# A change to a kernel

A Trainium2 kernel in Tile for eight cores. Each change is traced through the code before it is run; then its result is given, and at the end why.

## The inputs

From the reference program:

~~~python
D_MODEL = 1024
BATCH = 1
SEQ = 512
DEPTH = 1
CHUNK = 64
N_META = 16
META_PAD = CHUNK - N_META
Q_BLOCK = 128
FOX_HEADS = 8
FOX_HEAD_DIM = 64
FOX_WIDTH = FOX_HEADS * FOX_HEAD_DIM
GDN_HEADS = 8
GDN_HEAD_DIM = 64
GDN_WIDTH = GDN_HEADS * GDN_HEAD_DIM
GDN_CONV = 4
D_FF = 2816
FFN_CONV = 3
IN_SPLITS = (3 * FOX_WIDTH, FOX_HEADS, 3 * GDN_WIDTH, GDN_WIDTH, GDN_HEADS, GDN_HEADS, 2 * D_MODEL)
IN_WIDTH = 3 * FOX_WIDTH + FOX_HEADS + 4 * GDN_WIDTH + 2 * GDN_HEADS + 2 * D_MODEL
RMS_EPS = 1e-6
NEG_INF = -1e30
kernel_name = "hybrid_fox_gdn_convffn_meta"
_first_inputs = setup_float32
_narrow_inputs = setup_float32
~~~

The reference program's inputs, by name, type and shape, before any split over the cores:

~~~text
x: bfloat16 [1, 512, 1024]
meta_tokens: bfloat16 [16, 1024]
w_in: bfloat16 [1, 1024, 5656]
fgt_bias: bfloat16 [1, 8]
gdn_conv_w: bfloat16 [1, 4, 1536]
gdn_a_log: bfloat16 [1, 8]
gdn_dt_bias: bfloat16 [1, 8]
gdn_norm_w: bfloat16 [1, 64]
gate_bias: bfloat16 [1, 2048]
w_branch_fox: bfloat16 [1, 512, 1024]
w_branch_gdn: bfloat16 [1, 512, 1024]
w_out: bfloat16 [1, 1024, 1024]
norm_mix_w: bfloat16 [1, 1024]
norm_ffn_w: bfloat16 [1, 1024]
ffn_w_up: bfloat16 [1, 1024, 5632]
ffn_conv_w: bfloat16 [1, 3, 5632]
ffn_conv_b: bfloat16 [1, 5632]
ffn_w_down: bfloat16 [1, 2816, 1024]
norm_final_w: bfloat16 [1024]
~~~

## The kernel

This version passes the check below.

~~~python
import numpy as np
import ml_dtypes
from concourse import mybir
import concourse.bass as bass
BF = mybir.dt.bfloat16
F = mybir.dt.float32
AF = mybir.ActivationFunctionType
OP = mybir.AluOpType
GROUPS = [list(range(8))]
EPS = 1e-6
NEG = -1e30
P = 106
NB = 5
T = P * NB
HALF = [(0, 3), (3, 2)]
KA = 6
LEVELS = (2, 4, 8, 16, 32, 64)
def input_shard_spec():
    return {}
def _consts():
    i = np.arange(128)
    p, f = i[:, None], i[None, :]
    ident = (p == f).astype(np.float32)
    blocks = [np.where(f > p, NEG, 0.0),
              np.where(f < p, NEG, 0.0),
              -(((p % 2 == 0) & (f == p + 1)).astype(np.float32))]
    for b in LEVELS:
        m = (((p // b) % 2 == 1) & (f // b == p // b - 1)).astype(np.float32)
        blocks.append(-m.T)
    eye = np.zeros((128, 448))
    eye[0:32, 96:128] = np.eye(32)
    eye[32:64, 320:352] = np.eye(32)
    blocks.append(eye)
    cb = np.concatenate(blocks, 1).astype(ml_dtypes.bfloat16)
    triu = (p <= f).astype(np.float32)
    stril = (p > f).astype(np.float32)
    quad = (p % 32 == f % 32).astype(np.float32)
    cf = np.concatenate([triu, stril, quad], 1).astype(ml_dtypes.bfloat16)
    return ident.astype(ml_dtypes.bfloat16), cb, cf
def kernel(tc, ins, outs, dbg=None):
    nc = tc.nc
    out = outs[0]
    V, S, G, PE, SP = nc.vector, nc.scalar, nc.gpsimd, nc.tensor, nc.sync
    ci_np, cb_np, cf_np = _consts()
    ci_d = nc.inline_tensor(ci_np, name="ci_tab")
    cb_d = nc.inline_tensor(cb_np, name="cb_tab")
    cf_d = nc.inline_tensor(cf_np, name="cf_tab")
    pid = SP.partition_id()
    with tc.sbuf_pool(name="sb", bufs=1) as sb, tc.sbuf_pool(name="wk", bufs=2) as wk, \
            tc.psum_pool(name="pp", bufs=6) as pp, tc.psum_pool(name="pq", bufs=1) as pq:
        def ps(shape, dt=F, name="ps"):
            return pp.tile(shape, dt, tag="ps", name=name)
        def mm(o, l, r, start=True, stop=True):
            PE.matmul(o, l, r, start=start, stop=stop, skip_group_check=True)
        x = ins["x"][0]
        meta = ins["meta_tokens"]
        w_in = ins["w_in"][0]
        identb_t = sb.tile([128, 128], BF, name="identb")
        cb = sb.tile([128, cb_np.shape[1]], BF, name="cb")
        cfb = sb.tile([128, 384], BF, name="cfb")
        identf_t = sb.tile([128, 128], F, name="identf")
        cf = sb.tile([128, 384], F, name="cf")
        S.dma_start(out=identb_t[:], in_=ci_d[:, :])
        junkA = sb.tile([128, 1024], BF, name="junkA")
        wz = sb.tile([128, 128], BF, name="wz")
        V.memset(wz[:], 0.0)
        xt = [sb.tile([P, 1024], BF, name=f"xt{b}") for b in range(NB)]
        V.memset(xt[4][96:P, :], 0.0)
        SP.dma_start(out=xt[0][0:16], in_=meta[:, :])
        SP.dma_start(out=xt[0][16:P], in_=x[0:90, :])
        for b in range(1, NB):
            n = min(P, 528 - b * P)
            SP.dma_start(out=xt[b][0:n], in_=x[b * P - 16:b * P - 16 + n, :])
        prowm = sb.tile([8, 128], BF, name="prowm")
        S.dma_start(out=prowm[:], in_=ins["norm_mix_w"][0].rearrange("(k p) -> k p", p=128))
        prow = sb.tile([32, 192], BF, name="prow")
        V.memset(prow[:], 0.0)
        def wload(name, cols):
            n = sum(c[1] for c in cols)
            t = sb.tile([128, 8, n], BF, name=name)
            o = 0
            for off, c in cols:
                SP.dma_start(out=t[:, :, o:o + c], in_=w_in[:, bass.ds(off, c)].rearrange("(k p) c -> p k c", p=128))
                o += c
            return t
        w_gqk = wload("w_gqk", [(pid * 64 + 1544, 64), (pid * 64 + 1544 + 512, 64)])
        w_nat = wload("w_nat", [(pid + 3592, 1), (pid + 3600, 1), (pid + 1536, 1), (pid * 64 + 3080, 64), (pid * 64 + 1024, 64)])
        hs = sb.tile([128, 4], BF, name="hs")
        V.memset(hs[:], 0.0)
        SP.dma_start(out=prow[0:4, :].rearrange("t (i c) -> t i c", i=3), in_=ins["gdn_conv_w"][0].rearrange("t (i c) -> t i c", i=3)[:, :, bass.ds(pid * 64, 64)])
        w_vq = wload("w_vq", [(pid * 64 + 1544 + 1024, 64), (pid * 64, 64)])
        SP.dma_start(out=hs[:, 2:3], in_=ins["gdn_dt_bias"][:, bass.ds(pid, 1)].partition_broadcast(128))
        SP.dma_start(out=hs[:, 3:4], in_=ins["gdn_a_log"][:, bass.ds(pid, 1)].partition_broadcast(128))
        SP.dma_start(out=hs[:, 0:1], in_=ins["fgt_bias"][:, bass.ds(pid, 1)].partition_broadcast(128))
        SP.dma_start(out=cfb[:], in_=cf_d[:, :])
        SP.dma_start(out=cb[:], in_=cb_d[:, :])
        w_fk = wload("w_fk", [(pid * 64 + 512, 64)])
        nw = sb.tile([128, 64], BF, name="nw")
        SP.dma_start(out=nw[:], in_=ins["gdn_norm_w"][0:1, :].partition_broadcast(128))
        xown = sb.tile([66, 1024], BF, name="xown")
        for hf in range(2):
            SP.dma_start(out=xown[hf * 32:hf * 32 + 32], in_=x[bass.ds(pid * 32 + hf * 256, 32), :])
        SP.dma_start(out=xown[64:66], in_=meta[14:16, :])
        SP.dma_start(out=prow[8:16, 0:128], in_=ins["norm_ffn_w"][0].rearrange("(k p) -> k p", p=128))
        SP.dma_start(out=prow[16:32, 0:128], in_=ins["gate_bias"][0].rearrange("(k p) -> k p", p=128))
        w_gate = [[sb.tile([128, 4, 1024], BF, name=f"w_gate{i}{kh}", tag=f"big{2 * i + kh}") for kh in range(2)] for i in range(2)]
        for i in range(2):
            for k in range(0, 8, 2):
                SP.dma_start(out=w_gate[i][k // 4][:, k % 4:k % 4 + 2], in_=w_in[k * 128:(k + 2) * 128, 3608 + 1024 * i:4632 + 1024 * i].rearrange("(k p) c -> p k c", p=128))
        w_br = []
        for nm in ("w_branch_fox", "w_branch_gdn"):
            t = sb.tile([128, 4, 1024], BF, name=nm)
            SP.dma_start(out=t[:], in_=ins[nm][0].rearrange("(p e) c -> p e c", e=4))
            w_br.append(t)
        w_o = [sb.tile([128, 4, 1024], BF, name=f"w_o{kh}") for kh in range(2)]
        for k in range(0, 8, 2):
            SP.dma_start(out=w_o[k // 4][:, k % 4:k % 4 + 2], in_=ins["w_out"][0][k * 128:(k + 2) * 128].rearrange("(k p) c -> p k c", p=128))
        w_up = [sb.tile([128, 8, 352], BF, name=f"w_up{g}") for g in range(2)]
        for g in range(2):
            for k in range(0, 8, 4):
                SP.dma_start(out=w_up[g][:, k:k + 4], in_=ins["ffn_w_up"][0][k * 128:(k + 4) * 128, bass.ds(pid * 352 + g * 2816, 352)].rearrange("(k p) c -> p k c", p=128))
        KR = [128, 128, 96]
        prow2 = sb.tile([24, 128], BF, name="prow2")
        V.memset(prow2[:], 0.0)
        fw, fb = ins["ffn_conv_w"][0], ins["ffn_conv_b"]
        for g in range(2):
            for k in range(3):
                r0 = g * 12 + k * 4
                SP.dma_start(out=prow2[r0:r0 + 3, 0:KR[k]], in_=fw[:, bass.ds(pid * 352 + g * 2816 + k * 128, KR[k])])
                SP.dma_start(out=prow2[r0 + 3:r0 + 4, 0:KR[k]], in_=fb[:, bass.ds(pid * 352 + g * 2816 + k * 128, KR[k])])
        w_dn = sb.tile([128, 3, 1024], BF, name="w_dn")
        SP.dma_start(out=w_dn[:, 0:2], in_=ins["ffn_w_down"][0][bass.ds(pid * 352, 256), :].rearrange("(k p) c -> p k c", p=128))
        SP.dma_start(out=w_dn[0:96, 2], in_=ins["ffn_w_down"][0][bass.ds(pid * 352 + 256, 96), :])
        wfb = sb.tile([128, 256], BF, name="wfb")
        nf = ins["norm_final_w"].rearrange("(c n) -> c n", c=4)
        for q in range(4):
            SP.dma_start(out=wfb[q * 32:(q + 1) * 32], in_=nf[q:q + 1, :].partition_broadcast(32))
        identb = identb_t[:]
        foxm = cb[:, 0:128]
        maskT = cb[:, 128:256]
        m1T = cb[:, 256:384]
        mT = [cb[:, 384 + 128 * i:512 + 128 * i] for i in range(6)]
        esel = cb[0:64, 1152:1600]
        V.tensor_copy(identf_t[:], identb)
        identf = identf_t[:]
        triu = cf[:, 0:128]
        stril = cf[:, 128:256]
        quadm = cf[:, 256:384]
        onesf = sb.tile([128, 128], F, name="onesf")
        V.memset(onesf[:], 1.0)
        onesb = sb.tile([128, 1], BF, name="onesb")
        V.memset(onesb[:], 1.0)
        nhalf = sb.tile([128, 8], F, name="nhalf")
        V.memset(nhalf[:], -0.5)
        phalf = sb.tile([128, 8], F, name="phalf")
        V.memset(phalf[:], 0.5)
        cst = sb.tile([128, 4], F, name="cst")
        V.memset(cst[:, 1:2], 1.0)
        junkV = sb.tile([128, 1024], BF, name="junkV")
        hTa = [sb.tile([128, KA, n * P], BF, name=f"hTa{h}") for h, (b0, n) in enumerate(HALF)]
        hTb = [sb.tile([128, 8 - KA, n * P], BF, name=f"hTb{h}") for h, (b0, n) in enumerate(HALF)]
        def hTk(h, k):
            return hTa[h][:, k] if k < KA else hTb[h][:, k - KA]
        ss = [sb.tile([P, n], F, name=f"ss{h}") for h, (b0, n) in enumerate(HALF)]
        rstd = [sb.tile([P, n], F, name=f"rstd{h}") for h, (b0, n) in enumerate(HALF)]
        rbc = [sb.tile([128, n * P], F, name=f"rbc{h}") for h, (b0, n) in enumerate(HALF)]
        mixw_t = sb.tile([128, 8], F, name="mixw")
        mixw = mixw_t[:]
        def mixload():
            ptm = ps([128, 8], BF, "ptm")
            PE.transpose(ptm[:], prowm[:], identb[0:8, 0:8])
            V.tensor_copy(mixw_t[:], ptm[:])
        def blk(h, j):
            b = HALF[h][0] + j
            p = ps([128, KA, P], BF, "xT")
            p2 = ps([128, 8 - KA, P], BF, "xT2")
            for k in range(8):
                PE.transpose(p[:, k] if k < KA else p2[:, k - KA], xt[b][:, k * 128:(k + 1) * 128], identb[0:P, 0:P])
            V.tensor_tensor(hTa[h][:, :, j * P:(j + 1) * P], p[:, 0:KA], mixw[:, 0:KA].unsqueeze(2).to_broadcast([128, KA, P]), OP.mult)
            for k in range(KA, 8):
                S.activation(hTb[h][:, k - KA, j * P:(j + 1) * P], p2[:, k - KA], AF.Copy, scale=mixw[:, k:k + 1])
        def sqs(h, j):
            b = HALF[h][0] + j
            acc = ss[h][:, j:j + 1]
            if b % 2 == 0:
                S.activation(junkA[0:P, :], xt[b][:], AF.Square, accum_out=acc)
            else:
                V.tensor_tensor_reduce(junkV[0:P, :], xt[b][:], xt[b][:], 1.0, 0.0, OP.mult, OP.add, acc)
        def stat(h):
            n = HALF[h][1]
            V.tensor_scalar(ss[h][:], ss[h][:], 1.0 / 1024, EPS, OP.mult, OP.add)
            G.tensor_tensor(rstd[h][:], ss[h][:], nhalf[0:P, 0:n], OP.pow)
        def rbcs(h):
            n = HALF[h][1]
            pr = ps([128, n * P], F, "pr")
            for j in range(n):
                mm(pr[:, j * P:(j + 1) * P], rstd[h][:, j:j + 1].to_broadcast([P, 128]), identf[0:P, 0:P])
            S.copy(rbc[h][:], pr[:])
        def proj(w, h, M, lo=0):
            n = HALF[h][1] * P
            p = ps([128, n], F, "proj")
            for k in range(8):
                mm(p[lo:lo + M], w[:, k, :], hTk(h, k), start=k == 0, stop=k == 7)
            return p
        uqk = [sb.tile([128, 3 + n * P], BF, name=f"uqk{h}") for h, (b0, n) in enumerate(HALF)]
        uvq = [sb.tile([128, 3 + n * P], BF, name=f"uvq{h}") for h, (b0, n) in enumerate(HALF)]
        V.memset(uqk[0][:, 0:3], 0.0)
        V.memset(uvq[0][:, 0:3], 0.0)
        def evac(u, h, p):
            n = HALF[h][1] * P
            V.tensor_tensor(u[h][:, 3:3 + n], p[:], rbc[h][:], OP.mult)
            if h == 0:
                V.tensor_copy(u[1][:, 0:3], u[0][:, 3 * P:3 * P + 3])
        nall = sb.tile([P, NB, 131], F, name="nall")
        znat = nall[:, :, 3:67]
        vnat = sb.tile([P, NB, 64], BF, name="vnat")
        fba = nall
        def nat(h):
            b0, n = HALF[h]
            for j in range(n):
                b = b0 + j
                p = ps([P, 131], F, "nat")
                for k in range(8):
                    mm(p[:], hTk(h, k)[:, j * P:(j + 1) * P], w_nat[:, k, :], start=k == 0, stop=k == 7)
                V.tensor_scalar(nall[:, b], p[:], rstd[h][:, j:j + 1], None, OP.mult)
        hsf = sb.tile([128, 4], F, name="hsf")
        y = sb.tile([P, NB, 2], F, name="y")
        e1 = sb.tile([P, NB, 2], F, name="e1")
        A_ = sb.tile([128, 1], F, name="A_")
        beta = sb.tile([P, NB], F, name="beta")
        sp = sb.tile([P, NB, 2], F, name="sp")
        g = sb.tile([P, NB], F, name="g")
        spf = sb.tile([P, NB], F, name="spf")
        def soft():
            V.tensor_scalar(y[:, :, 0], fba[:, :, 2], hsf[0:P, 0:1], -1.0, OP.add, OP.mult)
            V.tensor_scalar(y[:, :, 1], fba[:, :, 1], hsf[0:P, 2:3], None, OP.add)
            S.activation(e1[:], y[:], AF.Abs)
            S.activation(e1[:], e1[:], AF.Exp, scale=-1.0)
            S.activation(A_[:], hsf[:, 3:4], AF.Exp)
            S.activation(beta[:], fba[:, :, 0], AF.Tanh, scale=0.5)
            S.activation(e1[:], e1[:], AF.Ln, bias=cst[0:P, 1:2])
        def soft1():
            V.scalar_tensor_tensor(sp[:], y[:], 0.0, e1[:], OP.max, OP.add)
            V.tensor_scalar(g[:], sp[:, :, 1], A_[0:P], -1.0, OP.mult, OP.mult)
            for h, (b0, n) in enumerate(HALF):
                V.tensor_tensor(gl_[h][:], stril[0:P, 0:P].unsqueeze(1).to_broadcast([P, n, P]),
                                g[:, b0:b0 + n].unsqueeze(2).to_broadcast([P, n, P]), OP.mult)
            G.tensor_scalar(beta[:], beta[:], 0.5, 0.5, OP.mult, OP.add)
            G.tensor_copy(spf[:], sp[:, :, 0])
        pgs = []
        def decay_mm():
            pg = ps([P, 2, NB], F, "pg")
            mm(pg[:, 0], triu[0:P, 0:P], g[:])
            mm(pg[:, 1], onesf[0:P, 0:P], g[:])
            pgs.append(pg)
        ge = sb.tile([P, 3, NB], F, name="ge")
        e = sb.tile([P, 3, NB], F, name="e")
        def decay():
            pg = pgs[0]
            V.tensor_copy(ge[:, 0], pg[:, 0])
            V.tensor_copy(ge[:, 2], pg[:, 1])
            V.tensor_tensor(ge[:, 1], ge[:, 2], ge[:, 0], OP.subtract)
            S.activation(e[:], ge[:], AF.Exp)
        DT = [sb.tile([P, n, P], F, name=f"DT{h}") for h, (b0, n) in enumerate(HALF)]
        gl_ = [sb.tile([P, n, P], F, name=f"gl{h}") for h, (b0, n) in enumerate(HALF)]
        def dts(h):
            b0, n = HALF[h]
            W = ps([P, n, P], F, "W")
            mm(W[:], identb[0:P, 0:P], maskT[0:P, 0:P].unsqueeze(1).to_broadcast([P, n, P]), True, False)
            for i in range(n):
                mm(W[:, i], gl_[h][:, i], triu[0:P, 0:P], False, i == n - 1)
            return lambda: S.activation(DT[h][:], W[:], AF.Exp)
        par = sb.tile([128, 8], F, name="par")
        cdq = [sb.tile([128, 128], BF, name=f"cdq{j}") for j in range(4)]
        cdv = [sb.tile([64, 64], BF, name=f"cdv{j}") for j in range(4)]
        def cwts():
            pt = ps([128, 2, 4], BF, "pt")
            PE.transpose(pt[:, 0], prow[0:4, 0:128], identb[0:4, 0:4])
            PE.transpose(pt[0:64, 1], prow[0:4, 128:192], identb[0:4, 0:4])
            V.tensor_copy(par[:, 0:4], pt[:, 0])
            V.tensor_copy(par[0:64, 4:8], pt[0:64, 1])
            for j in range(4):
                V.tensor_scalar(cdq[j][:], identb, par[:, j:j + 1], None, OP.mult)
            for j in range(4):
                S.activation(cdv[j][:], identb[0:64, 0:64], AF.Copy, scale=par[0:64, 4 + j:5 + j])
        kvT = [sb.tile([128, n * P], BF, name=f"kvT{h}") for h, (b0, n) in enumerate(HALF)]
        qT = [sb.tile([64, n * P], BF, name=f"qT{h}") for h, (b0, n) in enumerate(HALF)]
        sqk = [sb.tile([64, n * P], BF, name=f"sqk{h}") for h, (b0, n) in enumerate(HALF)]
        sqq = [sb.tile([64, n * P], BF, name=f"sqq{h}") for h, (b0, n) in enumerate(HALF)]
        def conv(h, kv):
            n = HALF[h][1] * P
            if kv:
                p = ps([128, n], F, "conv")
                for j in range(4):
                    mm(p[0:64], cdq[j][:, 64:128], uqk[h][:, j:j + n], j == 0, j == 3)
                for j in range(4):
                    mm(p[64:128], cdv[j][:], uvq[h][0:64, j:j + n], j == 0, j == 3)
                d, M = kvT[h], 128
            else:
                p = ps([64, n], F, "convq")
                for j in range(4):
                    mm(p[:], cdq[j][:, 0:64], uqk[h][:, j:j + n], j == 0, j == 3)
                d, M = qT[h], 64
            th = wk.tile([128, 3 * P], F, name="th")
            def fin_():
                S.activation(th[0:M, 0:n], p[:], AF.Tanh, scale=0.5)
                V.scalar_tensor_tensor(d[:], th[0:M, 0:n], 1.0, p[:], OP.add, OP.mult)
                if kv:
                    V.tensor_tensor(sqk[h][:], d[0:64], d[0:64], OP.mult)
                else:
                    S.activation(sqq[h][:], d[0:64], AF.Square)
            return fin_
        zs = sb.tile([P, NB, 64], F, name="zs")
        nwf = sb.tile([128, 64], F, name="nwf")
        dd = [dict(), dict()]
        def gdn(h):
            b0, n = HALF[h]
            r = dd[h]
            def t_(shape, dt, name):
                return sb.tile(shape, dt, name=f"{name}_{h}")
            def ck(t, i):
                return t[:, i * P:(i + 1) * P]
            def bcm(m):
                return m[0:P, 0:P].unsqueeze(1).to_broadcast([P, n, P])
            css = ps([P, 2, 4], F, "css")
            for i in range(n):
                mm(css[:, 0, i:i + 1], ck(sqk[h], i), onesb[0:64, :])
            KK = ps([P, n, P], F, "KK")
            for i in range(n):
                kk = ck(kvT[h], i)[0:64]
                mm(KK[:, i], kk, kk)
            c = t_([P, n], F, "c")
            kn = t_([P, n], F, "kn")
            V.tensor_scalar(kn[:], css[:, 0, 0:n], 4e-6, None, OP.add)
            V.reciprocal(c[:], kn[:])
            V.tensor_tensor(c[:], c[:], beta[:, b0:b0 + n], OP.mult)
            yield
            NT = t_([P, n, P], BF, "NT")
            for i in range(n):
                V.scalar_tensor_tensor(NT[:, i], KK[:, i], c[:, i:i + 1], DT[h][:, i], OP.mult, OP.mult)
            pn = ps([P, n, 128], BF, "pn")
            for i in range(n):
                PE.transpose(pn[:, i], ck(kvT[h], i), identb)
            U = wk.tile([P, n, P], BF, name=f"U{h}")
            V.tensor_tensor(U[:], NT[:], bcm(m1T), OP.mult)
            V.tensor_tensor(U[:], U[:], bcm(identb), OP.add)
            NmT = []
            for li in range(6):
                t = t_([P, n, P], BF, f"NmT{li}")
                (V if li < 2 else G).tensor_tensor(t[:], NT[:], bcm(mT[li]), OP.mult)
                NmT.append(t)
            G.tensor_tensor(kn[:], kn[:], phalf[0:P, 0:n], OP.pow)
            yield
            pT0 = ps([P, n, P], BF, "pT0")
            for i in range(n):
                PE.transpose(pT0[:, i], U[:, i], identb[0:P, 0:P])
            Tt = wk.tile([P, n, P], BF, name=f"T{h}")
            S.copy(Tt[:], pT0[:])
            yield
            kvn = t_([P, n, 128], BF, "kvn")
            S.copy(kvn[:], pn[:])
            for li in range(6):
                pX = ps([P, n, P], F, "pX")
                for i in range(n):
                    mm(pX[:, i], NmT[li][:, i], Tt[:, i])
                X = wk.tile([P, n, P], BF, name=f"X{h}")
                if h == 0:
                    V.tensor_copy(X[:], pX[:])
                else:
                    S.copy(X[:], pX[:])
                yield
                last = li == 5
                pU = ps([P, n, P], F, "pU")
                for i in range(n):
                    mm(pU[:, i], X[:, i], U[:, i])
                if not last:
                    pT = ps([P, n, P], F, "pT")
                    mm(pT[:], identb[0:P, 0:P], Tt[:], True, False)
                    for i in range(n):
                        mm(pT[:, i], U[:, i], X[:, i], False, i == n - 1)
                    Tt = wk.tile([P, n, P], BF, name=f"T{h}")
                    S.copy(Tt[:], pT[:])
                Un = wk.tile([P, n, P], BF, name=f"U{h}")
                V.tensor_tensor(Un[:], pU[:], U[:], OP.add)
                U = Un
                if li == 0:
                    rhs = t_([P, n, 128], BF, "rhs")
                    kt = t_([P, n, 64], BF, "kt")
                    ce = t_([P, 3, n], F, "ce")
                    V.tensor_scalar(ce[:, 0], kn[:], 0.5, None, OP.mult)
                    V.tensor_scalar(ce[:, 1], e[:, 0, b0:b0 + n], -1.0, None, OP.mult)
                    V.tensor_tensor(ce[:, 2], c[:], e[:, 1, b0:b0 + n], OP.mult)
                    def bce(i):
                        return ce[:, i].unsqueeze(2).to_broadcast([P, n, 64])
                    G.tensor_tensor(rhs[:, :, 0:64], kvn[:, :, 64:128], bce(0), OP.mult)
                    G.tensor_tensor(rhs[:, :, 64:128], kvn[:, :, 0:64], bce(1), OP.mult)
                    G.tensor_tensor(kt[:], kvn[:, :, 0:64], bce(2), OP.mult)
                if li == 3:
                    KQ = ps([P, n, P], F, "KQ")
                    for i in range(n):
                        mm(KQ[:, i], ck(kvT[h], i)[0:64], ck(qT[h], i))
                    AT = t_([P, n, P], BF, "AT")
                    for i in range(n):
                        V.scalar_tensor_tensor(AT[:, i], KQ[:, i], c[:, i:i + 1], DT[h][:, i], OP.mult, OP.mult)
                if li == 4:
                    css = ps([P, 4], F, "cssq")
                    for i in range(n):
                        mm(css[:, i:i + 1], ck(sqq[h], i), onesb[0:64, :])
                    qe = t_([P, n], F, "qe")
                    V.tensor_scalar(qe[:], css[:, 0:n], 64e-6, 64 * 4e-12, OP.mult, OP.add)
                if last:
                    r["U"] = U
                yield
            pv = ps([P, n, 128], F, "pv")
            for i in range(n):
                mm(pv[:, i], U[:, i], rhs[:, i])
            vk = t_([P, n, 128], BF, "vk")
            if h == 0:
                V.tensor_copy(vk[:], pv[:])
            else:
                S.copy(vk[:], pv[:])
            yield
            pM = ps([64, n, 64], F, "pM")
            for i in range(n):
                mm(pM[:, i], vk[:, i, 64:128], kt[:, i], True, False)
                mm(pM[:, i], cdI[:, b0 + i], identb[0:64, 0:64], False, True)
            pB = ps([64, n, 64], F, "pB")
            for i in range(n):
                mm(pB[:, i], kt[:, i], vk[:, i, 0:64])
            MT = t_([64, n, 64], BF, "MT")
            S.copy(MT[:], pM[:])
            Bs = t_([64, n, 64], F, "Bs")
            V.tensor_copy(Bs[:], pB[:])
            r.update(AT=AT, qe=qe, Bs=Bs, MT=MT, vk=vk)
            yield
        qd = [sb.tile([64, n, P], F, name=f"qd{h}", tag=f"gl{h}") for h, (b0, n) in enumerate(HALF)]
        cdI = sb.tile([64, NB, 64], BF, name="cdI")
        def qdec(h):
            b0, n = HALF[h]
            p = ps([64, n, P], F, "Vp")
            for i in range(n):
                mm(p[:, i], g[:, b0 + i:b0 + i + 1].to_broadcast([P, 64]), triu[0:P, 0:P])
            S.activation(qd[h][:], p[:], AF.Exp)
        def qdec2(h):
            n = HALF[h][1]
            V.tensor_tensor(qd[h][:], qd[h][:], qT[h][:].rearrange("p (n t) -> p n t", n=n), OP.mult)
        def qmat(h):
            b0, n = HALF[h]
            r = dd[h]
            pQ = ps([64, n, P], F, "pQ")
            for i in range(n):
                mm(pQ[:, i], r["vk"][:, i, 64:128], r["AT"][:, i])
            QM = sb.tile([64, n, P], BF, name=f"QM_{h}")
            V.tensor_tensor(QM[:], pQ[:], qd[h][:], OP.add)
            r["QM"] = QM
        onf = sb.tile([P, NB, 64], BF, name="onf")
        fk = sb.tile([128, T], BF, name="fk")
        nc8 = sb.tile([P, T], F, name="nc8")
        def slots(dst, src):
            pot = ps([64, T], BF, "pot")
            for b in range(NB):
                PE.transpose(pot[:, b * P:(b + 1) * P], src[:, b], identb[0:P, 0:P])
            V.tensor_copy(dst[:, :, 0:64].rearrange("p s (h t) -> p h s t", h=2), pot[:, 16:528].rearrange("p (h s t) -> p h s t", h=2, s=8))
            V.tensor_copy(dst[:, :, 64:66], pot[:, 14:16].unsqueeze(1).to_broadcast([64, 8, 2]))
        def a2a(i):
            inc = ca.remote_dma_broadcast_einops(orc[i][:], osl[i][:], remote_sem=ca.sems[i], rearrange="R (d e) S f -> S (R d) e f", sizes={"e": 4})
            ca.wait_inc(ca.sems[i], inc, acquire=[orc[i][:]])
        osl = [sb.tile([64, 8, 66], BF, name=f"osl{i}") for i in range(2)]
        orc = [sb.tile([128, 4, 66], BF, name=f"orc{i}") for i in range(2)]
        pre = sb.tile([P, NB], F, name="pre")
        def fkp(h):
            b0, n = HALF[h]
            p = proj(w_fk, h, 64, 64)
            V.tensor_tensor(fk[64:128, b0 * P:(b0 + n) * P], p[64:128], rbc[h][64:128], OP.mult)
        def prefix():
            G.memset(pre[:, 0:1], 0.0)
            for b in range(4):
                G.tensor_tensor(pre[:, b + 1:b + 2], pre[:, b:b + 1], spf[:, b:b + 1], OP.add)
        def csum(h):
            b0, n = HALF[h]
            pc = ps([P, n, P], F, "pc")
            for i in range(n):
                mm(pc[:, i], spf[:, b0 + i:b0 + i + 1].to_broadcast([P, P]), triu[0:P, 0:P], True, False)
                mm(pc[:, i], pre[:, b0 + i:b0 + i + 1].to_broadcast([P, P]), onesf[0:P, 0:P], False, True)
            S.activation(nc8[:, b0 * P:(b0 + n) * P], pc[:].rearrange("p n t -> p (n t)"), AF.Copy, scale=8.0)
        def foxb(b):
            h = 0 if b < 3 else 1
            j = b - HALF[h][0]
            nk = (b + 1) * P
            lq = uvq[h][64:128, 3 + j * P:3 + (j + 1) * P]
            pieces = [(0, nk)] if nk <= 512 else [(0, 4 * P), (4 * P, P)]
            s2 = wk.tile([P, T], F, name="s2")
            mx = wk.tile([P, 2], F, name="mx")
            for pi, (k0, w) in enumerate(pieces):
                sp_ = pq.tile([128, 512], F, name="S_", tag="S_") if pi == 0 else ps([128, 512], F, "S_2")
                dg = k0 + w == nk
                mm(sp_[0:P, 0:w], lq, fk[64:128, k0:k0 + w], True, not dg)
                if dg:
                    mm(sp_[0:P, w - P:w], identb[0:P, 0:P], foxm[0:P, 0:P], False, True)
                V.tensor_tensor_reduce(s2[:, k0:k0 + w], sp_[0:P, 0:w], nc8[:, k0:k0 + w], 0.125, -3e38, OP.add, OP.max, mx[:, pi:pi + 1])
            if len(pieces) > 1:
                V.tensor_tensor(mx[:, 0:1], mx[:, 0:1], mx[:, 1:2], OP.max)
            V.tensor_scalar(mx[:, 0:1], mx[:, 0:1], -1.0, None, OP.mult)
            yield
            pb = wk.tile([P, T], BF, name="pb")
            lsum = wk.tile([P, 1], F, name="lsum")
            S.activation(pb[:, 0:nk], s2[:, 0:nk], AF.Exp, bias=mx[:, 0:1], accum_out=lsum[:])
            yield
            V.reciprocal(lsum[:], lsum[:])
            pP = ps([P, NB, P], BF, "pP")
            for jj in range(b + 1):
                PE.transpose(pP[:, jj], pb[:, jj * P:(jj + 1) * P], identb[0:P, 0:P])
            PT = wk.tile([P, NB, P], BF, name="PT")
            S.copy(PT[:, 0:b + 1], pP[:, 0:b + 1])
            yield
            pO = ps([P, 64], F, "pO")
            for jj in range(b + 1):
                mm(pO[:], PT[:, jj], vnat[:, jj], jj == 0, jj == b)
            S.activation(onf[:, b], pO[:], AF.Copy, scale=lsum[:])
            yield
        def foxy():
            for q in range(2):
                py = ps([128, 4, 66], F, "pyf")
                for k in range(4):
                    for ee in range(4):
                        mm(py[:, k], w_br[0][:, ee, (q * 4 + k) * 128:(q * 4 + k + 1) * 128], orc[0][:, ee], ee == 0, ee == 3)
                V.scalar_tensor_tensor(mf[q][:], gth[0][:, q * 4:q * 4 + 4], 1.0, py[:], OP.add, OP.mult)
                yield
        mf = [sb.tile([128, 4, 66], BF, name=f"mf{q}") for q in range(2)]
        gth = [sb.tile([128, 8, 66], F, name=f"gth{gi}") for gi in range(2)]
        parl = sb.tile([128, 32], F, name="parl")
        ffnw = parl[:, 8:16]
        gb = sb.tile([128, 16], F, name="gb")
        hTo = sb.tile([128, 8, 66], BF, name="hTo")
        xT = sb.tile([128, 8, 66], BF, name="xT")
        def gates_pre():
            so_ = sb.tile([66, 1], F, name="sown")
            S.activation(junkA[0:66, :], xown[:], AF.Square, accum_out=so_[:])
            V.tensor_scalar(so_[:], so_[:], 1.0 / 1024, EPS, OP.mult, OP.add)
            G.tensor_tensor(so_[:], so_[:], nhalf[0:66, 0:1], OP.pow)
            V.tensor_scalar(nwf[:], nw[:], 0.5, None, OP.mult)
            zt = sb.tile([P, NB, 64], F, name="zt", tag="junkV")
            S.activation(zt[:], znat, AF.Tanh, scale=0.5)
            V.scalar_tensor_tensor(zs[:], zt[:], 1.0, znat, OP.add, OP.mult)
            G.tensor_tensor(zs[:], zs[:], nwf[0:P].unsqueeze(1).to_broadcast([P, NB, 64]), OP.mult)
            yield
            pxT = ps([128, 8, 66], BF, "pxT")
            for k in range(8):
                PE.transpose(pxT[:, k], xown[:, k * 128:(k + 1) * 128], identb[0:66, 0:66])
            S.copy(xT[:], pxT[:])
            ptl = ps([128, 32], BF, "ptl")
            PE.transpose(ptl[:], prow[:, 0:128], identb[0:32, 0:32])
            V.tensor_copy(parl[:], ptl[:])
            xnf = sb.tile([66, 1024], F, name="xnf")
            V.tensor_scalar(xnf[:], xown[:], so_[:], None, OP.mult)
            V.tensor_scalar(gb[:], parl[:, 16:32], 0.5, None, OP.mult)
            yield
            for q in range(2):
                p = ps([128, 4, 66], F, "xoT")
                for k in range(4):
                    PE.transpose(p[:, k], xnf[:, (q * 4 + k) * 128:(q * 4 + k + 1) * 128], identf[0:66, 0:66])
                V.tensor_tensor(hTo[:, q * 4:q * 4 + 4], p[:], mixw[:, q * 4:q * 4 + 4].unsqueeze(2).to_broadcast([128, 4, 66]), OP.mult)
                yield
        def gates():
            for q in range(4):
                p = ps([128, 4, 66], F, "pgt")
                for k4 in range(4):
                    cc_ = q * 4 + k4
                    for k in range(8):
                        mm(p[:, k4], w_gate[cc_ // 8][k // 4][:, k % 4, (cc_ % 8) * 128:(cc_ % 8 + 1) * 128], hTo[:, k], k == 0, k == 7)
                    if k4 % 2 == 1:
                        yield
                for k4 in range(4):
                    cc_ = q * 4 + k4
                    S.activation(gth[cc_ // 8][:, cc_ % 8], p[:, k4], AF.Tanh, scale=0.5, bias=gb[:, cc_:cc_ + 1])
                yield
        def chain(*gs):
            for g_ in gs:
                yield from g_
        ga = gdn(0)
        gb_ = gdn(1)
        gt = gates()
        fy = foxy()
        gp = gates_pre()
        l1 = chain(foxb(0), foxb(2), foxb(4))
        l2 = chain(foxb(1), foxb(3))
        done = set()
        def step(s):
            if id(s) in done:
                return
            try:
                next(s)
            except StopIteration:
                done.add(id(s))
        ET = mybir.EngineType
        with tc.collective(replica_groups=GROUPS, shared_outs=[orc[0][:], orc[1][:]], sems=2) as ca, \
                tc.manual_schedule(engines={ET.PE, ET.Activation, ET.DVE, ET.Pool}):
            pw_ = pq.tile([128, 512], F, name="pw_", tag="pw_")
            def warm(c):
                for i in range(c):
                    mm(pw_[:].rearrange("p (a b) -> p a b", a=4), wz[:], wz[:].unsqueeze(1).to_broadcast([128, 4, 128]), True, True)
            warm(7)
            mixload()
            blk(0, 0)
            sqs(0, 0)
            sqs(0, 1)
            blk(0, 1)
            warm(1)
            blk(0, 2)
            sqs(0, 2)
            warm(1)
            blk(1, 0)
            blk(1, 1)
            stat(0)
            sqs(1, 0)
            sqs(1, 1)
            stat(1)
            G.tensor_copy(cf[:], cfb[:])
            G.tensor_copy(hsf[:], hs[:])
            pa0 = proj(w_gqk, 0, 128)
            rbcs(0)
            pa1 = proj(w_gqk, 1, 128)
            evac(uqk, 0, pa0)
            rbcs(1)
            cwts()
            nat(0)
            evac(uqk, 1, pa1)
            nat(1)
            soft()
            pa0 = proj(w_vq, 0, 128)
            evac(uvq, 0, pa0)
            pa1 = proj(w_vq, 1, 128)
            evac(uvq, 1, pa1)
            f0 = conv(0, True)
            f1 = conv(1, True)
            soft1()
            prefix()
            d0 = dts(0)
            f0()
            d1 = dts(1)
            f1()
            warm(1)
            step(ga)
            step(gb_)
            d0()
            f2 = conv(0, False)
            step(ga)
            d1()
            step(gb_)
            f2()
            f3 = conv(1, False)
            decay_mm()
            f3()
            decay()
            fkp(0)
            V.tensor_copy(vnat[:], nall[:, :, 67:131])
            step(ga)
            step(gb_)
            fkp(1)
            step(gp)
            rnd = 0
            for b in range(NB):
                G.tensor_scalar(cdI[:, b], identb[0:64, 0:64], e[0:64, 2, b:b + 1], None, OP.mult)
            sent = []
            def fox_send():
                if id(l1) in done and id(l2) in done and not sent:
                    sent.append(1)
                    slots(osl[0], onf)
                    a2a(0)
            while "U" not in dd[0] or "U" not in dd[1]:
                step(ga)
                step(gb_)
                if rnd == 0:
                    csum(0)
                    csum(1)
                step(gp)
                if rnd >= 2:
                    step(l1)
                if rnd >= 3:
                    step(l2)
                    if "U" not in dd[1]:
                        step(gt)
                rnd += 1
            step(ga)
            step(gb_)
            step(l1)
            step(l2)
            qdec(0)
            step(gt)
            step(ga)
            step(gb_)
            step(gt)
            S0 = sb.tile([64, NB, 64], BF, name="Sst")
            og = sb.tile([P, NB, 64], BF, name="og")
            V.tensor_copy(S0[:, 1], dd[0]["Bs"][:, 0])
            def scan(i):
                r = dd[0 if i < 3 else 1]
                ii = i if i < 3 else i - 3
                pS = ps([64, 64], F, "pS")
                mm(pS[:], r["MT"][:, ii], S0[:, i])
                V.tensor_tensor(S0[:, i + 1], pS[:], r["Bs"][:, ii], OP.add)
            def outp(h):
                b0, n = HALF[h]
                r = dd[h]
                po = ps([P, n, 64], F, "po")
                for i in range(n):
                    b = b0 + i
                    mm(po[:, i], r["AT"][:, i], r["vk"][:, i, 0:64], True, b == 0)
                    if b:
                        mm(po[:, i], r["QM"][:, i], S0[:, b], False, True)
                yield
                o2 = sb.tile([P, n, 64], F, name=f"o2{h}", tag=f"DT{h}")
                S.activation(o2[:], po[:], AF.Square)
                o_ = sb.tile([P, n, 64], F, name=f"o_{h}", tag=f"rbc{h}")
                V.tensor_tensor(o_[:], po[:], zs[:, b0:b0 + n], OP.mult)
                so = sb.tile([P, n], F, name=f"so{h}")
                V.reduce_sum(so[:], o2[:], axis=mybir.AxisListType.X)
                V.scalar_tensor_tensor(so[:], so[:], 1.0 / 64, r["qe"][:], OP.mult, OP.add)
                G.tensor_tensor(so[:], so[:], nhalf[0:P, 0:n], OP.pow)
                yield
                V.tensor_tensor(og[:, b0:b0 + n], o_[:], so[:].unsqueeze(2).to_broadcast([P, n, 64]), OP.mult)
                yield
            oA, oB = outp(0), outp(1)
            pws = [ps([128, 4, 66], F, f"pw{q}") for q in range(2)]
            for q in range(2):
                mm(pws[q][:], wz[:], wz[:, 0:66].unsqueeze(1).to_broadcast([128, 4, 66]), True, False)
            def wout(src, kq, q, stop=False):
                for j in range(4):
                    for k in range(4):
                        mm(pws[q][:, j], w_o[kq][:, k, (q * 4 + j) * 128:(q * 4 + j + 1) * 128], src[kq][:, k], False, stop and j == 3 and k == 3)
            scan(1)
            while id(l1) not in done or id(l2) not in done:
                step(l1)
                step(l2)
            scan(2)
            qdec2(0)
            qdec(1)
            scan(3)
            fox_send()
            qmat(0)
            step(gt)
            qdec2(1)
            qmat(1)
            step(oA)
            step(oA)
            step(oB)
            step(oB)
            step(fy)
            step(oA)
            step(fy)
            wout(mf, 0, 0)
            step(oB)
            slots(osl[1], og)
            for _ in range(60):
                step(gt)
            wout(mf, 0, 1)
            wout(mf, 1, 0)
            wout(mf, 1, 1)
            a2a(1)
        h2f = [sb.tile([128, 8, 258], BF, name=f"h2f{hf}", tag=f"big{hf}") for hf in range(2)]
        rec = [sb.tile([128, 8, 256], BF, name=f"rec{hf}", tag=f"big{2 + hf}") for hf in range(2)]
        ev = [sb.tile([128, 8, 256], BF, name="ev0", tag="w_branch_fox")] + [sb.tile([64, 8, 256], BF, name=f"ev{1 + i}", tag=("w_branch_gdn", "hTa0")[i]) for i in range(2)]
        with tc.collective(replica_groups=GROUPS, shared_outs=[t[:] for t in h2f + rec + ev], sems=7) as cc, \
                tc.manual_schedule(engines={ET.PE, ET.Activation, ET.DVE, ET.Pool}):
            h1 = sb.tile([128, 8, 66], F, name="h1", tag="xnf")
            h1h = sb.tile([128, 8, 66], BF, name="h1h", tag="xt0")
            h1l = sb.tile([128, 8, 66], BF, name="h1l", tag="xt1")
            mg = [sb.tile([128, 4, 66], BF, name=f"mg{q}") for q in range(2)]
            for q in range(2):
                py = ps([128, 4, 66], F, "pyg")
                for k in range(4):
                    for ee in range(4):
                        mm(py[:, k], w_br[1][:, ee, (q * 4 + k) * 128:(q * 4 + k + 1) * 128], orc[1][:, ee], ee == 0, ee == 3)
                V.scalar_tensor_tensor(mg[q][:], gth[1][:, q * 4:q * 4 + 4], 1.0, py[:], OP.add, OP.mult)
            for kq in range(2):
                for q in range(2):
                    wout(mg, kq, q, kq == 1)
            sq = sb.tile([128, 8, 66], BF, name="sq", tag="xt4")
            pr1 = ps([66, 1], F, "pr1")
            for q in range(2):
                qs_ = slice(q * 4, q * 4 + 4)
                V.scalar_tensor_tensor(h1[:, qs_], pws[q][:], 0.5, xT[:, qs_], OP.mult, OP.add)
                S.activation(sq[:, qs_], h1[:, qs_], AF.Square, scale=1.0 / 32)
                for k in range(q * 4, q * 4 + 4):
                    mm(pr1[:], sq[:, k], onesb[:], k == 0, k == 7)
            r1 = sb.tile([66, 1], F, name="r1")
            V.tensor_scalar(r1[:], pr1[:], EPS, None, OP.add)
            r2 = sb.tile([66, 1], F, name="r2")
            G.tensor_tensor(r2[:], r1[:], nhalf[0:66, 0:1], OP.pow)
            hw_ = sb.tile([128, 8, 66], F, name="hw_", tag="junkV")
            V.tensor_tensor(hw_[:], h1[:], ffnw.unsqueeze(2).to_broadcast([128, 8, 66]), OP.mult)
            S.copy(h1h[:], h1[:])
            warm(2)
            prr = ps([128, 66], F, "prr")
            mm(prr[:], r2[:].to_broadcast([66, 128]), identf[0:66, 0:66])
            h2s = [sb.tile([128, 8, 32], BF, name=f"h2s{hf}") for hf in range(2)]
            for hf in range(2):
                ts = slice(hf * 32, hf * 32 + 32)
                V.tensor_tensor(h2s[hf][:], hw_[:, :, ts], prr[:, ts].unsqueeze(1).to_broadcast([128, 8, 32]), OP.mult)
                inc = cc.remote_dma_broadcast_einops(h2f[hf][:, :, 2:258], h2s[hf][:], remote_sem=cc.sems[hf], repeat="R p k f -> S p k (R f)")
                if hf == 0:
                    V.tensor_tensor(h2f[0][:, :, 0:2], hw_[:, :, 64:66], prr[:, 64:66].unsqueeze(1).to_broadcast([128, 8, 2]), OP.mult)
                cc.wait_inc(cc.sems[hf], inc, acquire=[h2f[hf][:]])
            V.tensor_tensor(h1l[:], h1[:], h1h[:], OP.subtract)
            pt2 = ps([128, 32], BF, "pt2")
            PE.transpose(pt2[:, 0:24], prow2[:], identb[0:24, 0:24])
            par2 = sb.tile([128, 24], F, name="par2")
            S.copy(par2[:], pt2[:, 0:24])
            tot = pq.tile([128, 2, 256], F, name="tot", tag="S_")
            mm(tot[:].rearrange("p a (b c) -> p (a b) c", b=2), wz[:], wz[:].unsqueeze(1).to_broadcast([128, 4, 128]), True, False)
            for src in (h1h, h1l):
                warm(2)
                for hf in range(2):
                    for k in range(8):
                        q, j = k // 2, k % 2
                        mm(tot[q * 32:q * 32 + 32, hf, j * 128:(j + 1) * 128], src[:, k, hf * 32:hf * 32 + 32], identb, False, False)
            V.tensor_copy(h2f[1][:, :, 0:2], h2f[0][:, :, 256:258])
            actT = [[sb.tile([128, 256], BF, name=f"actT{k}{hf}") for hf in range(2)] for k in range(3)]
            def up(k, hf):
                R_ = KR[k]
                cv = []
                for gi in range(2):
                    p = ps([R_, 258], F, "pu")
                    for kk in range(8):
                        mm(p[:], w_up[gi][:, kk, k * 128:k * 128 + R_], h2f[hf][:, kk], kk == 0, kk == 7)
                    pc0 = gi * 12 + k * 4
                    a0 = wk.tile([128, 256], F, name=f"a0{gi}", tag=("s2", "a01")[gi])
                    S.activation(a0[0:R_], p[:, 2:258], AF.Identity, scale=par2[0:R_, pc0 + 2:pc0 + 3], bias=par2[0:R_, pc0 + 3:pc0 + 4])
                    V.scalar_tensor_tensor(a0[0:R_], p[:, 1:257], par2[0:R_, pc0 + 1:pc0 + 2], a0[0:R_], OP.mult, OP.add)
                    V.scalar_tensor_tensor(a0[0:R_], p[:, 0:256], par2[0:R_, pc0:pc0 + 1], a0[0:R_], OP.mult, OP.add)
                    cv.append(a0)
                th = wk.tile([128, 256], F, name="thf", tag="th")
                S.activation(th[0:R_], cv[0][0:R_], AF.Tanh, scale=0.5)
                V.scalar_tensor_tensor(th[0:R_], th[0:R_], 1.0, cv[0][0:R_], OP.add, OP.mult)
                o4 = actT[k][hf][0:R_].rearrange("p (b r i) -> p r b i", b=2, r=8)
                G.tensor_tensor(o4, th[0:R_].rearrange("p (r b i) -> p r b i", b=2, r=8), cv[1][0:R_].rearrange("p (r b i) -> p r b i", b=2, r=8), OP.mult)
            part = [[sb.tile([128, 2, 2, 256], BF, name=f"part{hf}{ch}", tag=("w_o0", "xt2", "w_o1", "xt3")[2 * hf + ch]) for ch in range(2)] for hf in range(2)]
            def send(hf, ch):
                inc = cc.remote_dma_broadcast_einops(rec[hf][ch * 64:(ch + 1) * 64], part[hf][ch][:].rearrange("p q b c -> p (q b) c"), remote_sem=cc.sems[2 + hf], rearrange="R (S i) j c -> S (j i) R c", sizes={"i": 16})
                if ch == 1:
                    cc.wait_inc(cc.sems[2 + hf], 2 * inc, acquire=[rec[hf][:]])
            def down(hf, mid=None):
                pd = {}
                for ks in ((0, 1), (2,)):
                    for ch in range(2):
                        for b in range(2):
                            if (b, ch) not in pd:
                                pd[b, ch] = ps([128, 512], F, "pd")
                            p = pd[b, ch]
                            for k in ks:
                                mm(p[:], actT[k][hf][0:KR[k], b * 128:(b + 1) * 128], w_dn[0:KR[k], k, ch * 512:(ch + 1) * 512], k == 0, k == 2)
                            if 2 in ks:
                                dst = part[hf][ch][:, :, b]
                                src = p[:].rearrange("p (q c) -> p q c", q=2)
                                if b == 0 or hf == 0:
                                    S.activation(dst, src, AF.Copy, scale=0.5)
                                else:
                                    V.tensor_scalar(dst, src, 0.5, None, OP.mult)
                        if 2 in ks:
                            send(hf, ch)
                    if mid is not None:
                        mid()
                        mid = None
            sf = [sb.tile([128, 1], F, name=f"sf{hf}") for hf in range(2)]
            def total(hf):
                for r in range(8):
                    mm(tot[:, hf], identb, rec[hf][:, r], False, r == 7)
                S.activation(junkA[:, 0:256], tot[:, hf], AF.Square, scale=1.0 / 32, accum_out=sf[hf][:])
            def pows(hf):
                pf2 = ps([128, 1], F, "pf2")
                mm(pf2[:], quadm, sf[hf][:])
                rf = sb.tile([128, 1], F, name=f"rf{hf}")
                V.tensor_scalar(rf[:], pf2[:], EPS, None, OP.add)
                rf2 = sb.tile([128, 1], F, name=f"rf2{hf}")
                G.tensor_tensor(rf2[:], rf[:], nhalf[:, 0:1], OP.pow)
                return rf2
            def final(hf, rf2):
                fin = sb.tile([128, 256], BF, name=f"fin{hf}")
                V.scalar_tensor_tensor(fin[:], tot[:, hf], rf2[:], wfb[:], OP.mult, OP.mult)
                for i in range(1 + hf):
                    n = 128 // (1 + hf)
                    e_ = ev[hf + i]
                    inc = cc.remote_dma_broadcast_einops(e_[:], fin[i * n:(i + 1) * n], remote_sem=cc.sems[4 + hf + i], repeat="R p f -> S p R f")
                    cc.wait_inc(cc.sems[4 + hf + i], inc, acquire=[e_[:]])
                    for q in range(n // 32):
                        o = out[0].rearrange("(h r t) (q c) -> h q t r c", h=2, t=32, q=4)[hf, q + 2 * i]
                        (SP, S)[hf * (q % 2)].dma_start(out=o, in_=e_[q * 32:(q + 1) * 32])
            for k in range(3):
                up(k, 0)
            up(0, 1)
            down(0)
            up(1, 1)
            up(2, 1)
            total(0)
            rfs = []
            down(1, lambda: rfs.append(pows(0)))
            final(0, rfs[0])
            warm(8)
            total(1)
            final(1, pows(1))
        if dbg is not None:
            dbg(locals())
~~~

## The check

Each version is built for the chip and then run in the instruction-level simulator with its race detector on. The run must end, and the outputs must be finite and agree with the reference within bounds. A version can fail by a data race, a semaphore race, a deadlock, NaN or inf, wrong values, a read of memory that it has not written, or a refusal by the build. The simulator fills memory that was never written with NaN and refuses most reads of bytes that still belong to an earlier tile. Tile gives a tile its slot at its first write; tiles of one tag take their slots in the order in which the code first writes them, while other ready work may be reordered; a deadlock over slots is found when the kernel is built.

## Change 1, to the kernel above

~~~diff
--- before.py
+++ after.py
@@ -383,7 +383,7 @@
                 Un = wk.tile([P, n, P], BF, name=f"U{h}")
                 V.tensor_tensor(Un[:], pU[:], U[:], OP.add)
                 U = Un
-                if li == 0:
+                if li == 2:
                     rhs = t_([P, n, 128], BF, "rhs")
                     kt = t_([P, n, 64], BF, "kt")
                     ce = t_([P, 3, n], F, "ce")
@@ -602,15 +602,15 @@
             warm(7)
             mixload()
             blk(0, 0)
-            sqs(0, 0)
-            sqs(0, 1)
             blk(0, 1)
             warm(1)
             blk(0, 2)
-            sqs(0, 2)
             warm(1)
             blk(1, 0)
             blk(1, 1)
+            sqs(0, 0)
+            sqs(0, 1)
+            sqs(0, 2)
             stat(0)
             sqs(1, 0)
             sqs(1, 1)
@@ -618,12 +618,12 @@
             G.tensor_copy(cf[:], cfb[:])
             G.tensor_copy(hsf[:], hs[:])
             pa0 = proj(w_gqk, 0, 128)
+            pa1 = proj(w_gqk, 1, 128)
             rbcs(0)
-            pa1 = proj(w_gqk, 1, 128)
             evac(uqk, 0, pa0)
-            rbcs(1)
             cwts()
             nat(0)
+            rbcs(1)
             evac(uqk, 1, pa1)
             nat(1)
             soft()
@@ -647,20 +647,9 @@
             step(ga)
             d1()
             step(gb_)
-            f2()
-            f3 = conv(1, False)
-            decay_mm()
-            f3()
-            decay()
-            fkp(0)
-            V.tensor_copy(vnat[:], nall[:, :, 67:131])
             step(ga)
             step(gb_)
-            fkp(1)
-            step(gp)
             rnd = 0
-            for b in range(NB):
-                G.tensor_scalar(cdI[:, b], identb[0:64, 0:64], e[0:64, 2, b:b + 1], None, OP.mult)
             sent = []
             def fox_send():
                 if id(l1) in done and id(l2) in done and not sent:
@@ -671,12 +660,26 @@
                 step(ga)
                 step(gb_)
                 if rnd == 0:
+                    f2()
+                    f3 = conv(1, False)
+                    f3()
+                if rnd == 1:
+                    decay_mm()
+                    fkp(0)
+                    decay()
+                    for b in range(NB):
+                        G.tensor_scalar(cdI[:, b], identb[0:64, 0:64], e[0:64, 2, b:b + 1], None, OP.mult)
+                if rnd == 2:
+                    fkp(1)
+                    V.tensor_copy(vnat[:], nall[:, :, 67:131])
                     csum(0)
+                if rnd == 3:
                     csum(1)
-                step(gp)
                 if rnd >= 2:
+                    step(gp)
+                if rnd >= 3:
                     step(l1)
-                if rnd >= 3:
+                if rnd >= 4:
                     step(l2)
                     if "U" not in dd[1]:
                         step(gt)
@@ -685,10 +688,9 @@
             step(gb_)
             step(l1)
             step(l2)
-            qdec(0)
-            step(gt)
             step(ga)
             step(gb_)
+            qdec(0)
             step(gt)
             S0 = sb.tile([64, NB, 64], BF, name="Sst")
             og = sb.tile([P, NB, 64], BF, name="og")
@@ -790,7 +792,7 @@
             hw_ = sb.tile([128, 8, 66], F, name="hw_", tag="junkV")
             V.tensor_tensor(hw_[:], h1[:], ffnw.unsqueeze(2).to_broadcast([128, 8, 66]), OP.mult)
             S.copy(h1h[:], h1[:])
-            warm(2)
+            warm(4)
             prr = ps([128, 66], F, "prr")
             mm(prr[:], r2[:].to_broadcast([66, 128]), identf[0:66, 0:66])
             h2s = [sb.tile([128, 8, 32], BF, name=f"h2s{hf}") for hf in range(2)]
~~~

### Trace

1. Hunks in order.
 a. `if li == 0` becomes `if li == 2` around `rhs`, `kt`, `ce` (SBUF; reads `kn`, `e`, `c`, `kvn`).
 b. The three `sqs(0, *)` calls move after all `blk` calls (`ss0`, `junkA`, `junkV`).
 c. `proj(w_gqk, 1)` moves before `rbcs(0)`; `rbcs(1)` moves after `nat(0)` (tag `ps`, `rbc1`).
 d. `f2`, `conv(1, False)`, `f3`, `decay_mm`, `decay`, `fkp(0)`, `vnat`, `fkp(1)`, the first `step(gp)` and the `cdI` loop leave the place before the loop.
 e. In the loop: `f2`/`f3` at round 0; decay, `fkp(0)` and `cdI` at round 1; `fkp(1)`, `vnat` and `csum(0)` at round 2; `csum(1)` at round 3; `gp` from round 2, `l1` from 3, `l2` and `gt` from 4.
 f. `qdec(0)` moves two steps later, and one `step(gt)` goes.
 g. `warm(2)` becomes `warm(4)`.

2. Stage numbers of `gdn`. Step 1 ends after `c`, step 2 after the `pow` on `kn`, step 3 after the `Tt` copy, and step 4 ends after `X` for li = 0. Then li's update is step 5 + 2·li. Both generators still get three steps before the loop, so round r runs step 4 + r. The li = 2 update is step 9, round 5; li = 3 is round 7; li = 4 is round 9; li = 5 is step 15, round 11, where `r["U"] = U` ends the loop.

3. Hunk a: are `e`, `kvn` and `kn` ready at round 5? `e` is written by `decay()` in round 1, `kvn` in round 0, and `kn` gets its `pow` in step 2. `rhs` is first read by `pv`, after li = 5, and `kt` by `pM`. The order holds. With the block left at li = 0 it would have run in round 1 ahead of `decay()`, so the two moves belong together.

4. Hunk b: `stat(0)` reads `ss[0]` columns 0 to 2, and `sqs(0, 0)`, `(0, 1)`, `(0, 2)` all stand before it. `stat(1)` still follows `sqs(1, 1)`. `blk` reads `xt` and `mixw` only. Closed by those lines.

5. Hunk c: PSUM slots. Live tiles run `pa0`, `pa1`, `pr`; `S.copy(rbc[h][:], pr[:])` frees `pr` and `evac(uqk, 0, pa0)` frees `pa0`. Then `pt` and three `nat` tiles pass, each freed by a VectorE multiply that needs only `rstd[0]`, while `pa1` stays. With `pr` of half 1 that is at most six, and every tile other than `pa1` is released by instructions that need nothing later on TensorE. `evac(uqk, 1, pa1)` follows `rbcs(1)`, and `uqk[1][:, 0:3]` is written by `evac` of half 0. No cycle.

6. Hunk d: `convq` of `f2` is now held over `pn0`, `pn1`, both `pT0` and both `pX`. Can six slots run out? After `d0`, `d1` and the `NT` lines, `W`, `css` and `KK` are released. Held: `convq`, `pn0`, `pn1`, two `pT0`: five. The `kvn` copies free the `pn` tiles before each `pX`, and `S.copy(Tt...)` frees `pT0`. If slots were strictly rotated, the second `pX` would fall on `convq`'s slot and its ScalarE copy stands before `f2`. But the printed `pws` pair is held while far more than six later `ps` tiles pass, so slots come from whichever are free. No deadlock here.

7. Round 1: `pU`, `pT` of both halves, then `pg`, then the `proj` tile of `fkp(0)`: six at once. The first four are released by VectorE adds and ScalarE copies placed earlier in the queues, and `pg` by `decay()`, after the projection of `fkp(0)`. `pgs[0]` exists before `decay()`. It drains.

8. `qT` and `sqq`: written at round 0, read by `KQ` at round 7 and `cssq` at round 9. `fk` and `nc8`: `foxb(0)` starts at round 3, after `fkp(0)` (1), `fkp(1)` (2) and `csum(0)` (2); `foxb(1)` starts at round 4; block 3 and up come after `csum(1)` in round 3. `vnat` is written at round 2 and first read in a fourth `foxb` step, round 6. `cdI` at round 1 precedes `pM`. All written first.

9. `gates_pre` against `gates`: is `hTo` complete when `gates` starts? `gates_pre` yields after `zs`, after `gb`, after q = 0 and after q = 1. The loop has `if rnd >= 2: step(gp)`, and no `step(gp)` remains earlier. So round 2 runs the `zs` part, round 3 the `xT`/`parl`/`xnf`/`gb` part, round 4 writes `hTo[:, 0:4]`, round 5 writes `hTo[:, 4:8]`.

10. `step(gt)` stands under `if rnd >= 4` with `"U" not in dd[1]`, which is true until round 11. In round 4, after `gp`'s third part, the first step of `gates` runs q = 0, k4 = 0 and 1: `mm(p[:, k4], w_gate[...], hTo[:, k], k == 0, k == 7)` for k = 0..7. At k = 4, 5, 6, 7 it reads `hTo[:, 4:8]`, which no line has written. The writer, `V.tensor_tensor(hTo[:, q * 4:q * 4 + 4], ...)` with q = 1, is traced in round 5.

11. Could the order be mended? Dependencies follow the traced order: the matmul is an earlier reader, so the later write becomes a write-after-read and waits for the matmul. TensorE is also under the manual schedule, so the order of the text stands on that engine. `hTo` has one buffer, its own tag and no memset, so columns 4 to 7 hold unwritten bytes.

12. Before the change, `gp` was stepped once before the loop and in rounds 0, 1 and 2, so q = 1 was written in round 2 and `gt` began in round 3. The change delays `gp` by three rounds and `gt` by one.

13. The rest: `qdec(0)` writes `qd0` on tag `gl0` after `dts` has read `gl_`, and `qdec2(0)` still follows it. The lost `step(gt)` is covered by `for _ in range(60)`. `warm(4)` only adds matmuls into `pw_`.

14. The finding is certain on every schedule: in round 4 the first gate matmuls read half of `hTo` before it exists. NaN in `gth` would follow, but the read of never-written memory comes first. Slot and data-order questions elsewhere closed. The forecast is a failure by reading unwritten memory.

Verdict before the run: it reads memory that it has not written, or goes out of bounds (chance of passing: 3 in 100).

### Result

The version read memory that it had not written, or went out of bounds.

~~~text
concourse.bass_interp.WorkerFailure: Worker process crashed during simulation: 1 (exit code 1), 2 (exit code 1), 3 (exit code 1), 4 (exit code 1), 5 (exit code 1), 6 (exit code 1), 7 (exit code 1), 8 (exit code 1)
Worker 1 raised RuntimeError: Attempt to read data for sbuf tensor hTo_294 (id: 113) accessed memory that's uninitialized
(The other workers' errors are in this exception's `raised`, and on stderr.)
~~~

## Trying a fix

Step 10 found it: `hTo_294` is the tile `hTo`, whose columns 4 to 7 the first `gates` step reads in round 4, one round before `gates_pre` writes them. The repair must finish the four `gp` steps first; starting `gp` at round 1 does so and keeps `gt` in place.

~~~diff
--- before.py
+++ after.py
@@ -676,5 +676,5 @@
                 if rnd == 3:
                     csum(1)
-                if rnd >= 2:
+                if rnd >= 1:
                     step(gp)
                 if rnd >= 3:
~~~

The four parts of `gates_pre` now fall in rounds 1 to 4, and in round 4 `step(gp)` stands before `step(gt)`, so all of `hTo` is written first. Round 1 gains only the `zs` part, which takes no PSUM tile; `pxT` and `ptl` in round 2 and `xoT` in rounds 3 and 4 are released at once. A slot deadlock or a fault that the first one hid remains possible but unlikely. Chance of passing: 90 in 100.

The patched version passed the check.

The run confirms that finishing `gates_pre` in round 4 is enough in the simulator, with slots and data order intact; the patched version was not run on a chip. The patch cures the fault: the writer now precedes the reader in the text. It gives up one round of the delay the change gave `gp`. Holding `step(gt)` back to round 5 would be another place to mend (not run).

## Why change 1 failed

The rule is that dependencies follow the traced order: in straight code like this kernel's, the bytes of a tile that a matmul reads must be written by a line traced before it, and a writer traced later only becomes a write-after-read. Before the change, the early `step(gp)` and rounds 0 to 2 kept this order. A chip would be harmed: the matmuls would take leftover SBUF bytes into `gth[0]` chunks 0 and 1, raising no error (not run).

The trace in hindsight. The forecast was right, and by the real cause. Steps 9 and 10 decided it, by counting the yields of `gates_pre` against the round gates.

Step 5 errs in a detail: `pt` is freed by the two `V.tensor_copy` lines into `par`, not by a multiply that needs `rstd[0]`; only the `nat` tiles are. Step 4 leaves out `identb`, which `blk` also reads. Both conclusions stand.

Step 11's remark on the manual schedule rested on behaviour not printed, but the traced dependency suffices without it. Step 6's free-slot reading was inferred from `pws`. The run of the patched version settles the slot, `qT`, `fk` and `cdI` doubts for the simulator, since those lines remain there.

To carry over. When generators are stepped under round gates and a change moves those gates, count the yields of the producer to its last write and of the consumer to its first read, and compare the rounds; where both fall in one round, compare the order of the two `step` calls. A first matmul group may read every slice of a tile that the producer fills over several yields.
